# A change to a kernel

A Trainium2 kernel in raw Bass. Each change is traced through the code before it is run; then its result is given, and at the end why.

## The inputs

From the reference program:

~~~python
D_MODEL = 1024
BATCH = 1
SEQ = 512
DEPTH = 1
MEM_LEN = 256
A_HEADS = 8
A_HEAD_DIM = 64
A_WIDTH = A_HEADS * A_HEAD_DIM
MOBA_BLOCK = 256
MOBA_TOPK = 3
Q_BLOCK = 128
G_HEADS = 4
G_WIDTH = D_MODEL - A_WIDTH
G_HEAD_V = G_WIDTH // G_HEADS
G_KEY_WIDTH = G_WIDTH // 2
G_HEAD_K = G_KEY_WIDTH // G_HEADS
G_GATE_RANK = 16
G_GATE_NORM = 16.0
G_CHUNK = 64
MIX_WIDTH = A_WIDTH + G_WIDTH
IN_SPLITS = (A_WIDTH, A_WIDTH, A_WIDTH, G_KEY_WIDTH, G_KEY_WIDTH, G_WIDTH, G_GATE_RANK, G_WIDTH)
IN_COLS = 3 * A_WIDTH + 2 * G_KEY_WIDTH + G_WIDTH + G_GATE_RANK + G_WIDTH
X_HEADS = 4
X_HEAD_DIM = D_MODEL // X_HEADS
D_FF = 4 * D_MODEL
RP_BUCKETS = 32
RP_MAX_DIST = 128
EPS = 1e-6
GMLP_WIDTH = 512
GMLP_GROUPS = 4
GMLP_GROUP_DIM = GMLP_WIDTH // GMLP_GROUPS
CHUNK = 128
ATTN_PATTERNS = ((128, 1), (512, 4), (2048, 16))
N_ATTN_GROUPS = len(ATTN_PATTERNS)
HEADS_PER_GROUP = 4
HEAD_DIM = 128
ATTN_GROUP_WIDTH = HEADS_PER_GROUP * HEAD_DIM
ROPE_DIM = HEAD_DIM // 4
def setup_inputs(seed=0):
    out = dict(first_inputs(seed))
    for name, value in second_inputs(seed + 1).items():
        if name != "x":
            out[name + "_2"] = value
    return out
def setup_inputs(seed=0):
    import zlib
    import numpy as np
    out = dict(_drawn_inputs(seed))
    spreads = {}
    factors = {'norm_xattn': 8.0,
     'norm_mem': 6.001,
     'b_gate_2': 8.0,
     'ln_v_bias_2': 5.854,
     'norm_mlp': 3.855}
    for name, (base, spread) in spreads.items():
        noise = np.random.default_rng([zlib.crc32(name.encode()), seed]).standard_normal(out[name].shape)
        drawn = base * np.exp(spread * noise) if base else spread * noise
        out[name] = __import__('jax').numpy.asarray(drawn.astype(out[name].dtype))
    for name, factor in factors.items():
        out[name] = (out[name] * factor).astype(out[name].dtype)
    return out
~~~

## The kernel

This version passes the check below. Parts that the changes do not touch are left out, as marked.

~~~python
import math
from contextlib import ExitStack
from itertools import chain
import numpy as np
import concourse.bass as bass
from concourse import mybir
F32 = mybir.dt.float32
F32R = mybir.dt.float32r
I32 = mybir.dt.int32
ACT = mybir.ActivationFunctionType
ALU = mybir.AluOpType
AX = mybir.AxisListType
P = 128
T = 512
TT = T // P
D = 1024
KC = D // P
M = 256
MT = M // P
A_HEADS, A_DIM = 8, 64
G_HEADS, G_DK, G_DV, G_RANK = 4, 64, 128, 16
# ... lines 22 to 25 left out
B_HEADS, B_DIM = 4, 128
PATTERNS = 3
RADIUS = 64
ROPE_DIM = 32
# ... lines 30 to 35 left out
NEAR = 2 * P
# ... lines 37 to 74 left out
INTO = ("q1", (0, 0), "q6", "q5", "q7", (0, 1), (1, 0))
# ... lines 76 to 83 left out
        self.kind, self.banks, self.fill = kind, banks, fill
        self.n, self.h, self.p = n, h, p
        self.out, self.major, self.src, self.dst = out, major, src, dst
        self.rows, self.half, self.bank, self.blk, self.mid = rows, half, bank, blk, mid
        self.first, self.splits = first, splits
        self.ready, self.qk_ready, self.after = ready, qk_ready, after
        self.tiles, self.gains, self.chunks, self.row, self.row_n = tiles, gains, chunks, row, row_n
        self.of = of
        self.fused = fused
        self.units, self.tiles_free, self.held = units, tiles_free, held
        self.roped, self.packed, self.rstd, self.xn, self.hi, self.xrows, self.smax, self.merged = (
            roped, packed, rstd, xn, hi, xrows, smax, merged)
        self.part, self.sum_a, self.sq = part, sum_a, sq
        self.nth, self.halved, self.mode, self.made = nth, halved, mode, made
# ... lines 98 to 100 left out
class Schedule:
# ... lines 102 to 120 left out
    def count(self, name, n):
        c = [self.counts.get(name, 0), 0]
        self.counts[name] = c[0] + n
        if self.body is not None:
            self.open.append((c, ("count", name)))
        return c
    def add(self, kind, banks=(), counts=(), **more):
        fields = dict(more)
        for name, n in dict(counts).items():
            fields[name] = self.count(name, n)
        st = Step(kind, list(banks), [self.fill(b) for b in banks], **fields)
        (self.items if self.body is None else self.body).append(st)
        return st
# ... lines 134 to 176 left out
        elif kind in UNITS:
# ... lines 178 to 181 left out
        self.before = (list(self.fills), dict(self.counts), self.group, self.n_units, self.n_raw, self.n_down)
        self.again = [u.slot for u in self.coming]
    def end_loop(self):
# ... lines 185 to 194 left out
        more = self.turns - 1
# ... lines 196 to 209 left out
        self.loads.append((self.turns, self.body_loads))
        self.body, self.open = None, []
    def gemm(self, *args, **more):
# ... lines 213 to 219 stand in the diff
        self.coming = self.units_of(g + 1) if g + 1 < len(GROUPS) else []
        if self.body is not None and self.group == self.before[2] + 4:
            for u, slot in zip(self.coming, self.again):
                u.slot = slot
        steps = halves * banks
# ... lines 225 to 231 stand in the diff
            if by_tile:
                self.early_free = free
# ... lines 234 to 281 left out
    def products(self, dst, first=False):
# ... lines 283 to 289 left out
        place = {u.slot: j for j, u in enumerate(self.mine)}
        ends = []
        squared = self.count("sq", 0)
        sums = self.add("sums", counts={"sum_a": 4}, sq=squared, held=self.count("lo_a", 0)).sum_a
        held = self.count("lo_a", 7)
        for j in range(7):
            bank = 4 + 2 * (j % 2)
            banks = (bank, bank + 1)
            splits = []
            for u in self.coming:
                after = place.get(u.slot, -1)
# ... lines 301 to 306 left out
def at(count, turn, plus=0):
    value, growth = count
    if turn is None or growth == 0:
        return value + plus
    assert value + plus > 0
    return turn * growth + (value + plus)
SIDE = (4, 5, 6, 7)
# ... lines 314 to 320 stand in the diff
    s = Schedule()
    s.applied, s.scaled_at, s.rstd_at, s.gained = [None] * TT, [None] * TT, {}, {}
    s.turned, s.added = {}, {}
    def go(steps, n):
        for _ in range(n):
            next(steps, None)
# ... lines 327 to 331 left out
        st = s.add("scale", counts={"rstd": 1, "xn": 1}, src=src, n=tt)
        if tt == 0:
            s.scaled = st.xn
    def scale(src, tt, at_):
        scale_rms(src, tt, at_)
        scale_by(src, tt)
    def transposed(tiles, gains, dst, src, of=None):
        chunks = [4, 5, 6, 7, 0, 1, 2, 3] if src == "mix" else list(range(KC))
        st = s.add("turn", range(KC), {"hi": KC}, tiles=tiles, gains=gains, dst=dst, src=src, chunks=chunks,
                   ready=all_out() if src == "mix" else None, of=of)
        return [(chunks.index(c), st.fill[chunks.index(c)], 1) for c in range(KC)]
    def norm(gain, dst, tiles=TT, of=None):
        return transposed(tiles, [gain] * KC, dst, s.scaled, of)
# ... lines 345 to 353 left out
    def moments(mode, tt, yg=None):
        st = s.add("moments", (), {"rstd": 1}, mode=mode, n=tt, yg=yg, mean=s.added["mix" if mode == "mix" else (mode, tt)])
# ... lines 356 to 359 left out
        st = s.add("apply", (), counts, mode=mode, n=tt, rstd=[s.rstd_at[mode, tt], 0],
                   made=None if from_psum else [s.gained[mode, tt], 0], ready=s.gained[mode, tt] if from_psum else None)
# ... lines 362 to 366 left out
        st = s.add("again", (), {"rstd": 1, "sq_sum": 2}, n=tt, xrows=s.applied[tt], mean=s.added["again", tt])
        s.rstd_at["again", tt] = st.rstd[0]
    def gain(tt):
        st = s.add("gain", (), {"xn": 2}, n=tt, rstd=[s.rstd_at["again", tt], 0])
# ... lines 371 to 373 left out
        st = s.add("turn2", (b, b + 1), mode=mode, n=tt, xn=s.scaled_at[tt])
        s.turned[tt] = st
        return filled_by(st)
    def turned(tt, sides=(0, 1), lowered_too=True):
# ... lines 378 to 381 left out
    def lowered(tt, sides=(0, 1)):
# ... lines 383 to 385 left out
        for tt in range(TT):
            go(steps, 1)
            work(tt)
    def ready():
        return [(b, s.fills_of(b), 0) for b in range(4)]
    def all_out():
        return [(b, s.fills_of(b), 0) for b in range(8)]
    def filled_by(st):
        return [(b, f, 1) for b, f in zip(st.banks, st.fill)]
    def run_mlp(dst, after_last, last):
        def up(after=None):
# ... lines 397 to 400 left out
        sums = s.count("sum_a", 4)
# ... lines 402 to 412 left out
        up(after="fold")
        after_last()
        steps = s.bank_steps("add", "tok", "parts", rows=4, halves=2, dst=dst)
# ... lines 416 to 419 left out
        last(s.bank_steps("add", "tok", "act", rows=4, halves=2, dst=dst, by_tile=True))
    for tt in range(TT):
# ... lines 422 to 429 left out
    steps = s.bank_steps("vg", "tok", "act")
    go(steps, 1)
    s.add("gate", (5, 6), qk_ready=qk_ready)
    go(steps, 2)
    last = len(LEVELS)
# ... lines 435 to 441 stand in the diff
        go(steps, 0 if n == 0 else 1 if n in (1, last - 1) else 2)
        s.levels[n] = s.add("level", SIDE[n % 2 * 2:n % 2 * 2 + 2], n=n, ready=all_out())
# ... lines 444 to 447 left out
    go(steps, 1)
# ... lines 449 to 475 stand in the diff
    s.gemm("qx", "T", "act", ready=act_ready, blk=0)
    half_done = ready()
    steps = s.bank_steps("qx", "T", "act", blk=1)
# ... lines 479 to 488 left out
    xo = s.ahead(s.bank_steps("add", "tok", "mid", dst="x", blk=0, in_parts=True))
# ... lines 490 to 504 left out
    tile_by_tile(s.bank_steps("add", "tok", "mid", dst="x", blk=1), lambda tt: scale("x", tt, "evac"))
# ... lines 506 to 509 left out
    def project(p, halved=None, of=None):
        for dst in ("q", "k"):
# ... lines 512 to 515 left out
        for tt in range(TT):
# ... lines 517 to 532 left out
        of = []
# ... lines 534 to 550 left out
        steps = project(p + 1) if p + 1 < PATTERNS else s.bank_steps("v", "tok", "act")
        qk = s.add("bt_qk", qk_banks(0), {"smax": 1}, h=0, p=p, roped=mine)
# ... lines 553 to 566 left out
    steps = s.bank_steps("u", "T", "act")
# ... lines 568 to 573 left out
    steps = s.bank_steps("gate", "T", "act", blk=0)
    go(steps, 4)
    steps = s.bank_steps("gate", "T", "act", blk=1)
# ... lines 577 to 589 left out
    first = list(s.bank_steps("mix", "tok", "act", ready=merged_ready, blk=0))
    guard("mix", ("sq_mix", first[-1].yg), (4, 8), EPS)
    steps, turned_at = s.bank_steps("mix", "tok", "act", blk=1), []
    for tt in range(TT):
        st = next(steps)
# ... lines 595 to 610 left out
    of = []
# ... lines 612 to 618 left out
        for tt in range(TT):
# ... lines 620 to 628 left out
def two_blocks(nc, a, out):
    s = make_schedule()
    with ExitStack() as ctx:
        def sem(name):
            return ctx.enter_context(nc.semaphore(name))
        slab_bytes = 212800 + 8 * 1024
        base = -(-nc.sbuf_base // 64) * 64
        ctx.enter_context(nc.sbuf_tensor("slab", [P, slab_bytes], mybir.dt.uint8, align_bytes=64))
        top = [0]
        KB = 1024
# ... lines 639 to 644 left out
        def place(name, where, shape, dtype=F32, skip=0):
            return nc.alloc_sbuf_tensor_at(name, [P] + shape, dtype, offset=base + region[where] + skip)
# ... lines 647 to 651 left out
        act_hi = place("act_hi", "act", [KC, T], F32R)
        act_lo = place("act_lo", "act", [KC, T], F32R, 16 * KB)
        mid_hi = [place(f"mid_hi{n}", "mid", [4, T], F32R, 16 * KB * n) for n in range(2)]
        mid_lo = [place(f"mid_lo{n}", "mid", [4, T], F32R, 16 * KB * n + 8 * KB) for n in range(2)]
# ... lines 656 to 663 left out
        ident = const("ident", [P])
        cols = const("cols", [NCOLS])
        row = const("row", [D])
# ... lines 667 to 674 left out
        near = const("near", [A_HEADS, NEAR])
# ... lines 676 to 679 left out
        nmax = const("nmax", [A_HEADS, TT])
        den = const("den", [A_HEADS, TT])
        rden = const("rden", [A_HEADS, TT])
# ... lines 683 to 698 left out
        vstat = const("vstat", [TT, 6])
        vmean = const("vmean", [TT, 2])
# ... lines 701 to 710 stand in the diff
        vg = place("vg", "mid", [TT, 4 * P], skip=8 * KB)
        sg = place("sg", "mid", [TT, 4 * P], skip=16 * KB)
        va = place("va", "mid", [TT, 4 * P], skip=24 * KB)
# ... lines 714 to 720 stand in the diff
        ex_g = place("ex_g", "x", [2, T], skip=4 * KB)
        lev = [place(f"lev{n}", "x", [2, T], skip=(8 + 4 * n) * KB) for n in range(2)]
        near_back = place("near_back", "u", [A_HEADS, NEAR])
        a_own = place("a_own", "v", [2, TT, 2, P])
        a_far = place("a_far", "x", [2, len(PAIRS), 2, P], skip=4 * KB)
        q_far = place("q_far", "u", [2, T])
        k_far = place("k_far", "u", [2, T], skip=4 * KB)
# ... lines 728 to 738 stand in the diff
        pt_x = [place(f"pt_x{h}", spot(h)[0], [MT, T], skip=(spot(h)[1] + 8) * KB) for h in range(X_HEADS)]
        sq = place("sq", "v", [4, T])
        s1, s2, s3, s4 = (place(name, "u", [2, 2 * P], skip=2 * n * KB) for n, name in enumerate(("s1", "s2", "s3", "s4")))
# ... lines 742 to 750 left out
        sums = {dst: place(f"sums_{dst}", where, [4, 2, 512]) for dst, where in (("x", "y"), ("y", "x"))}
# ... lines 752 to 760 left out
        p_b = lambda st: (p_band if st.p == 0 else p_own)[st.h % 2]
        pt_band, pt_own = slot("pt_band", 4, [n_band], 8 * n_band), slot("pt_own", 4, [n_own], 8 * n_own)
        pt_b = lambda st: pt_band if st.p == 0 else pt_own
# ... lines 764 to 774 left out
        psum = ctx.enter_context(nc.psum_tensor("banks", [P, 8, 512], F32))
# ... lines 776 to 779 left out
        bank_done = [sem(f"bank_done{b}") for b in range(8)]
        bank_free = [sem(f"bank_free{b}") for b in range(8)]
# ... lines 782 to 785 left out
        hi_made = sem("hi_made")
# ... lines 787 to 793 left out
        xn_made = sem("xn_made")
        x_rows = sem("x_rows")
        x_in = [sem(f"x_in{tt}") for tt in range(TT)]
        mem_in, cols_in, const_in, glr_in, table_in = (sem(n) for n in ("mem_in", "cols_in", "const_in", "glr_in", "table_in"))
        glr_hi, glr_lo, gate_abs, gate_log, cum_made = (sem(n) for n in ("glr_hi", "glr_lo", "gate_abs", "gate_log", "cum_made"))
        pad_made, lev_diff, lev_exp, lev_made, far_exp, far_made, far_diff, own_clear = (
# ... lines 800 to 806 stand in the diff
        mirror_in = sem("mirror_in")
# ... lines 808 to 824 left out
        def wait(eng, s_, value):
            if not isinstance(value, int) or value > 0:
                eng.wait_ge(s_, value)
# ... lines 828 to 841 left out
        def wait_ready(eng, ready, turn):
            for b, count, plus in ready:
                wait(eng, bank_free[b], at(count, turn, plus))
# ... lines 845 to 853 left out
        def col(name, n=0, rows=P):
            return cols[0:rows, COLS[name] + n:COLS[name] + n + 1]
# ... lines 856 to 861 left out
        def each(ap, n):
            return ap.unsqueeze(2).broadcast_to([ap.shape[0], ap.shape[1], n])
# ... lines 864 to 897 left out
        def blocks_of(p):
            return BAND if p == 0 else OWN
        block = ctx.enter_context(nc.Block())
# ... lines 901 to 946 left out
        def _(pe):
# ... lines 948 to 955 left out
            def begin(bank, count, turn):
                wait(pe, bank_free[bank], at(count, turn))
# ... lines 958 to 1034 left out
            def handle(st, turn):
# ... lines 1036 to 1062 left out
                elif k == "flip":
                    pe.wait_ge(mirror_in, 16)
                    pe.wait_ge(near_in, 16)
                    for n in range(4):
                        begin(SIDE[n], st.fill[n], turn)
# ... lines 1068 to 1091 stand in the diff
                    begin(4, st.fill[0], turn)
                    pe.wait_ge(glr_lo, 1)
# ... lines 1094 to 1097 left out
                elif k == "gate":
                    wait(pe, bank_free[4], at(s.glr.fill[0], None, 1))
# ... lines 1100 to 1153 left out
                elif k == "glaout":
                    for i in range(TT):
# ... lines 1156 to 1159 left out
                        for h in range(G_HEADS):
                            for j in range(i + 1):
                                lhs = a_own[:, h % 2, i, h // 2, :] if j == i else a_far[:, h % 2, PAIRS.index((j, i)), h // 2, :]
# ... lines 1163 to 1181 stand in the diff
                        if n % 4 == 0:
                            begin(b, st.fill[n // 4], turn)
# ... lines 1184 to 1268 left out
        def _(act):
            step = [0]
            def then(ins):
                step[0] += 1
                ins.then_inc(act_step, 1)
                act.wait_ge(act_step, step[0])
# ... lines 1275 to 1346 left out
            def handle(st, turn):
# ... lines 1348 to 1417 left out
                elif k == "again":
                    tt = st.n
                    halves = [sumsq[:, tt:tt + 1], sumsq[:, 12 + tt:13 + tt]]
                    for half in range(2):
                        act.wait_ge(x_rows, at(st.xrows, turn, half + 1))
                        part = slice(512 * half, 512 * half + 512)
# ... lines 1424 to 1428 left out
                    act.activation(rstd[:, 4 + tt:5 + tt], lnv[:, 4 + tt:5 + tt], ACT.Exp, scale=-0.5).then_inc(rstd_made, 1)
                elif k == "turned":
                    g = st.half
                    b = st.of.banks[g]
                    act.wait_ge(bank_done[b], at(st.of.fill[g], turn, 1))
                    act.activation(act_hi[:, 4 * g:4 * g + 4, st.n * P:st.n * P + P], psum[:, b, :].rearrange("q (c t) -> q c t", c=4),
                                   ACT.Copy).then_inc(hi_made, 1)
                elif k == "turn":
                    act.wait_ge(cols_in, 32)
# ... lines 1438 to 1447 stand in the diff
                        act.activation(ex_g[:, pair, :], psum[:, 5 + pair, :], ACT.Abs, bias=col("b_gate", pair)
# ... lines 1449 to 1451 left out
                    act.activation(ex_g[:], ex_g[:], ACT.Ln, bias=1.0).then_inc(gate_log, 1)
                    for n in range(2):
                        act.wait_ge(lev_diff, 2 * n + 2)
                        act.activation(ex_g[:], ex_g[:], ACT.Exp, scale=1.0 / G_NORM).then_inc(lev_exp, 1)
                elif k == "flip":
                    for n in range(0, 4, 2):
                        act.wait_ge(bank_done[SIDE[n]], at(st.fill[n], turn, 1))
# ... lines 1459 to 1465 left out
                elif k == "farprep":
# ... lines 1467 to 1471 left out
                    act.activation(k_far[:], k_far[:], ACT.Exp, scale=1.0 / G_NORM).then_inc(far_exp, 1)
                elif k == "far":
                    for n in range(0, len(PAIRS), 2):
                        b = SIDE[n % 4]
                        act.wait_ge(bank_done[b], at(st.fill[n], turn, 1))
                        act.activation(a_far[:, n % 2, n - n % 2:n - n % 2 + 2].rearrange("q t c i -> q (t c i)"), psum[:, b, :], ACT.Copy).then_inc(bank_free[b], 1)
# ... lines 1478 to 1498 stand in the diff
                        act.activation(dst[:, 4 * part * P:4 * part * P + w], psum[:, b, 0:w], ACT.Copy).then_inc(bank_free[b], 1)
                elif k == "ca_qk":
                    act.wait_ge(smax, at(st.smax, turn, 1))
                    for tt in range(TT):
                        b = st.banks[tt // 2]
                        ins = act.activation(p_x[st.h][:, tt, :], psum[:, b, tt % 2 * M:tt % 2 * M + M], ACT.Exp,
                                             bias=nmax[:, st.h, tt:tt + 1], accum_out=den[:, st.h, tt:tt + 1])
                        if tt % 2:
                            ins.then_inc(bank_free[b], 1)
# ... lines 1508 to 1516 left out
                elif k == "bt_qk":
                    blocks = blocks_of(st.p)
# ... lines 1519 to 1551 left out
        def _(dve):
            step = [0]
            def then(ins):
                step[0] += 1
                ins.then_inc(dve_step, 1)
                dve.wait_ge(dve_step, step[0])
# ... lines 1558 to 1623 left out
            def handle(st, turn):
# ... lines 1625 to 1691 left out
                elif k == "guard":
                    signal, count = st.made
# ... lines 1694 to 1696 left out
                elif k == "gain":
# ... lines 1698 to 1700 left out
                    for half in range(2):
                        part = slice(512 * half, 512 * half + 512)
                        dve.scalar_tensor_tensor(y[:, tt, part], x[:, tt, part], rstd[:, 4 + tt:5 + tt], row3[:, part], ALU.mult, ALU.mult
                                                 ).then_inc(xn_made, 1)
                elif k == "lowered":
                    g = st.half
                    b = st.of.banks[g]
                    dve.wait_ge(hi_made, at(st.made, turn, 1))
                    part = (slice(None), slice(4 * g, 4 * g + 4), slice(st.n * P, st.n * P + P))
                    dve.tensor_tensor(act_lo[part], psum[:, b, :].rearrange("q (c t) -> q c t", c=4), act_hi[part], ALU.subtract
                                      ).then_inc(bank_free[b], 1)
                elif k == "turn":
# ... lines 1713 to 1725 stand in the diff
                    dve.tensor_copy(glr_t[:], psum[0:G_RANK, 4, :]).then_inc(bank_free[4], 1)
                elif k == "gate":
                    for pair in range(2):
                        dve.wait_ge(gate_abs, pair + 1)
                        ins = dve.tensor_scalar(lev[0][:, pair, :], psum[:, 5 + pair, :], col("b_gate", pair), 0.0, ALU.add, ALU.min)
                        ins.then_inc(bank_free[5 + pair], 1)
                    dve.wait_ge(gate_log, 1)
                    for pair in range(2):
                        dve.wait_ge(bank_free[5 + pair], at(st.fill[pair], turn, 1))
                    then(dve.tensor_tensor(lev[0][:], lev[0][:], ex_g[:], ALU.subtract))
                    for pair in range(2):
                        for tt in range(TT):
                            part = slice(tt * P, tt * P + P)
                            ins = dve.tensor_tensor_scan(cum[:, pair, part], lev[0][:, pair, part], lev[0][:, pair, part], 0.0,
# ... lines 1740 to 1781 left out
                elif k == "farmid":
                    dve.wait_ge(lev_diff, 2 * len(LEVELS))
                    dve.wait_ge(far_made, 2)
                    for pair in range(2):
# ... lines 1786 to 1789 left out
                        dve.tensor_scalar(q_mid[:, pair, 2, :], q_far[:, pair, 3 * P:4 * P], decay[:, pair, 2:3],
                                          decay[:, pair, 1:2], ALU.mult, ALU.mult).then_inc(far_made, 1)
# ... lines 1792 to 1796 left out
                elif k == "glaout":
                    for i in range(TT):
                        dve.wait_ge(sq_g, i + 1)
# ... lines 1800 to 1831 stand in the diff
                    b = st.banks[0]
                    dve.tensor_reduce(nmax[:, st.h, :], psum[:, b:b + 2, :].rearrange("q b (t m) -> q (b t) m", t=2), AX.X, ALU.max,
                                      negate=True).then_inc(smax, 1)
# ... lines 1835 to 1837 left out
                    dve.tensor_tensor(p_x[st.h][:], p_x[st.h][:], each(rden[:, st.h, :], M), ALU.mult).then_inc(px_made, 1)
# ... lines 1839 to 1937 left out
        def _(pool):
# ... lines 1939 to 1949 left out
            def handle(st, turn):
# ... lines 1951 to 1980 left out
                elif k == "gemm":
                    if st.out == "merge":
                        b = st.bank
                        pool.wait_ge(hi_made, at(st.hi, turn, 1))
                        pool.tensor_tensor(act_lo[:, 4 * st.half + b, :], gate[st.half][:, b, :], act_hi[:, 4 * st.half + b, :],
                                           ALU.subtract).then_inc(bank_free[b], 1)
# ... lines 1987 to 1989 left out
                        level(n, st)
# ... lines 1991 to 1996 stand in the diff
                    pool.dma_start(bias_dram, bias_row[0:A_HEADS, :]).then_inc(bias_out, 16)
                    pool.wait_ge(bias_out, 16)
                    toeplitz = bass.AP(tensor=bias_dram.tensor, offset=0, ap=[[1, P], [REL, A_HEADS], [1, NEAR]])
                    pool.dma_start(near_back[:], toeplitz).then_inc(near_in, 16)
# ... lines 2001 to 2009 stand in the diff
                elif k == "load2":
# ... lines 2011 to 2106 left out
    half = ROPE_DIM // 2
# ... lines 2108 to 2125 left out
    tiles = []
    for name, r0, rows, c0, n in GROUPS:
# ... lines 2128 to 2133 left out
    a["weights"] = np.concatenate(tiles)
# ... lines 2135 to 2154 left out
~~~

## The check

Each version is built for the chip and then run in the instruction-level simulator with its race detector on. The run must end, and the outputs must be finite and agree with the reference within bounds. A version can fail by a data race, a semaphore race, a deadlock, NaN or inf, wrong values, a read of memory that it has not written, or a refusal by the build. The simulator fills memory that was never written with NaN and refuses most reads of bytes that still belong to an earlier tile.

## Change 1, to the kernel above

~~~diff
--- before.py
+++ after.py
@@ -213,7 +213,7 @@
         for _ in self.bank_steps(*args, **more):
             pass
     def bank_steps(self, out, major, src, rows=KC, banks=4, halves=1, ready=None, blk=0, mid=None, dst=None, p=None,
-             after=None, fused=False, pairs=False, by_tile=False, halved=None, of=None, in_parts=False):
+             after=None, fused=False, pairs=False, by_tile=False, halved=None, of=None, in_parts=False, banks_at=None):
         g, together = self.group, []
         self.group += 1
         self.mine = self.coming
@@ -225,7 +225,7 @@
         free = [] if g == 0 else [(b, self.fills_of(b)) for b in ((3, 5) if pairs else (self.last_bank,))]
         for i in range(steps):
             half, b = divmod(i, banks) if not by_tile else (i % 2, i // 2)
-            bank = b if not by_tile else 2 * (b % 2) + half
+            bank = 2 * (b % 2) + half if by_tile else banks_at[b] if banks_at else b
             if pairs and i == 0 and seven(g + 1) and g + 1 not in self.loaded:
                 self.add("tsum", held=self.cell(self.coming[0].load, "down"))
             splits_lo = None
@@ -314,7 +314,8 @@
 CAUSAL = [(i, k) for i in range(TT) for k in range(i + 1)]
 BAND = [(i, k) for i in range(TT) for k in range(max(0, i - 1), min(TT, i + 2))]
 OWN = [(i, i) for i in range(TT)]
-ROW_PLACES = [(3, 0, 0, True), (2, 1, 0, False), (0, 1, 3 * P, True), (1, 2, 0, True)]
+SCORES = (3, 4, 5, 6, 7)
+SCORE_PLACES = [(0, 3, 0, 0), (1, 3, 2, 0), (0, 2, 1, 0), (1, 2, 3, 0), (0, 1, 4, 0), (1, 0, 3, 3 * P), (0, 0, 1, 3 * P), (1, 1, 4, 2 * P)]
 BAND_PLACES = [(1, 0, 0, True), (2, 1, 0, True), (0, 2, 0, False), (3, 2, 2 * P, True)]
 PAIRS = [(j, i) for i in range(TT) for j in range(i)]
 def make_schedule():
@@ -435,7 +436,7 @@
     s.levels = {last: s.add("level", SIDE, n=last, qk_ready=qk_ready)}
     go(steps, 4)
     steps = chain(s.bank_steps("rg", "tok", "act"), s.bank_steps("qa", "T", "act"), s.bank_steps("ka", "T", "act"),
-                  s.bank_steps("va", "tok", "act"))
+                  s.bank_steps("va", "tok", "act", banks_at=(0, 1, 2, 0)))
     go(steps, 2)
     near_ready = filled_by(s.add("flip", SIDE))
     for n in range(last):
@@ -449,27 +450,43 @@
     s.add("far", [SIDE[n % 4] for n in range(len(PAIRS))])
     go(steps, 1)
     s.add("glaout", SIDE)
-    go(steps, 1)
-    qk = [s.add("sa_qk", (0, 1, 2), {"smax": 4}, h=0, ready=near_ready + ready())]
-    go(steps, 16)
-    qk.append(s.add("sa_qk", (4, 5, 6), {"smax": 4}, h=1))
-    t = [s.add("sa_t", qk[h].banks, h=h, ready=filled_by(qk[h])) for h in range(2)]
     for tt in range(MT):
         scale("mem", tt, "mem")
-    for h in range(2):
-        s.add("sa_pv", ((7, 3)[h],), h=h, ready=filled_by(t[h]))
-    mem_ready = norm("norm_mem", "memT", MT)
-    steps = chain(s.bank_steps("kx", "T", "memT", ready=mem_ready, blk=0), s.bank_steps("kx", "T", "memT", blk=1),
+    go(steps, 1)
+    scored, turned_p, values = [], [], []
+    def scores(p):
+        scored.append(s.add("sa_qk", SCORES, {"smax": 7}, n=p, ready=near_ready if p == 0 else None))
+    def shares(p):
+        s.add("sa_scale", n=p, ready=filled_by(scored[p]))
+    def weights(p):
+        turned_p.append(s.add("sa_t", SCORES, n=p, held=s.count("shares_t", 2)))
+    def heads(p):
+        values.append(s.add("sa_pv", (2,), {"hi": 1}, n=p, ready=filled_by(turned_p[p])))
+    def mem_turn(chunks, banks):
+        st = s.add("mem_turn", banks, {"hi": len(chunks)}, chunks=chunks, xn=s.scaled)
+        return [(st.banks[n // 2], st.fill[n // 2], 1) for n in range(len(chunks))]
+    scores(0)
+    go(steps, 16)
+    shares(0)
+    mem_ready = mem_turn(range(6), (0, 1, 2))
+    weights(0)
+    mem_ready += mem_turn(range(6, KC), (0,))
+    steps = chain(s.bank_steps("kx", "T", "memT", ready=mem_ready, blk=0, banks_at=(0, 1, 0, 1)),
+                  s.bank_steps("kx", "T", "memT", blk=1, banks_at=(0, 1, 0, 1)),
                   s.bank_steps("vx", "tok", "memT", banks=2, blk=0), s.bank_steps("vx", "tok", "memT", banks=2, blk=1))
-    for h in range(2, A_HEADS):
-        qk = s.add("sa_qk", (4, 5, 6), {"smax": 4}, h=h)
+    for p in range(1, A_HEADS // 2):
+        scores(p)
+        heads(p - 1)
+        go(steps, 2 if p < 3 else 1)
+        shares(p)
         go(steps, 1)
-        t = s.add("sa_t", (4, 5, 6), h=h, ready=filled_by(qk))
+        weights(p)
         go(steps, 1)
-        s.add("sa_pv", (7,), h=h, ready=filled_by(t))
+    s.add("reload", ready=filled_by(turned_p[-1]))
+    heads(p)
+    st = s.add("og_turn", (4, 5, 6, 7), {"hi": 4})
+    mix_ready = [(2, values[n].fill[0], 1) for n in range(4)] + filled_by(st)
     go(steps, 16)
-    s.add("reload", ready=ready())
-    mix_ready = transposed(TT, [None] * 4 + ["g_norm"] * 4, "mid", "mix")
     s.gemm("add", "tok", "mid", ready=mix_ready, dst="x", blk=0, after="x_back")
     tile_by_tile(s.bank_steps("add", "tok", "mid", dst="x", blk=1), lambda tt: scale("x", tt, "evac"))
     act_ready = norm("norm_xattn", "act")
@@ -701,10 +718,10 @@
         ws_t = place("ws_t", "const", [4, P], skip=cat[0])
         bs_row = place("bs_row", "const", [4, P], skip=cat[0] + 2 * KB)
         assert cat[0] + 4 * KB <= 23 * KB
-        mem = place("mem_tok", "v", [MT, D])
+        mem = place("mem_tok", "more", [MT, D])
         memn = place("mem_n", "u", [MT, D])
-        mem_hi = place("mem_hi", "x", [KC, M], F32R)
-        mem_lo = place("mem_lo", "x", [KC, M], F32R, 8 * KB)
+        mem_hi = place("mem_hi", "act", [KC, M], F32R)
+        mem_lo = place("mem_lo", "act", [KC, M], F32R, 8 * KB)
         kx = place("kx", "v", [KC, M])
         vx = place("vx", "u", [MT, D])
         qk_g = place("qk_g", "mid", [4, T])
@@ -714,7 +731,6 @@
         g_hi = place("g_hi", "mid", [KC, P], F32R, 16 * KB)
         g_lo = place("g_lo", "mid", [KC, P], F32R, 20 * KB)
         g_raw = place("g_raw", "mid", [KC, G_RANK], skip=24 * KB)
-        og = place("og", "mid", [TT, 4 * P])
         qa = place("qa", "y", [4, T])
         ka = place("ka", "y", [4, T], skip=8 * KB)
         cum = place("cum", "x", [2, T])
@@ -728,11 +744,8 @@
         q_mid = place("q_mid", "x", [2, 3, P])
         square_g = nc.alloc_sbuf_tensor_at("square_g", [P, 2, T], F32, offset=base + region["const"] + phase)
         n_causal = len(CAUSAL) * P
-        p_even, p_odd = (place(f"p_a{n}", "act", [n_causal], skip=n * 4 * n_causal) for n in range(2))
-        p_first = place("p_first", "x", [n_causal])
-        p_a = lambda h: p_first if h == 0 else (p_even, p_odd)[h % 2]
-        pt_a = [place(f"pt_a{n}", "act", [n_causal], skip=(2 + n) * 4 * n_causal) for n in range(2)]
-        o_a = place("o_a", "act", [TT, 4 * P], skip=24 * KB)
+        p_a = [place(f"p_a{h}", *(("x", [n_causal], F32, 4 * n_causal * h) if h < 3 else ("more", [n_causal]))) for h in range(4)]
+        pt_a = place("pt_a", "act", [2 * n_causal], skip=16 * KB)
         qx = place("qx", "y", [KC, T])
         spot = lambda h: ("mid", 16 + 4 * h) if h < 2 else ("act", 4 * (h - 2))
         p_x = [place(f"p_x{h}", spot(n)[0], [TT, M], skip=spot(n)[1] * KB) for h, n in enumerate((0, 1, 0, 3))]
@@ -800,7 +813,7 @@
             sem(n) for n in ("pad_made", "lev_diff", "lev_exp", "lev_made", "far_exp", "far_made", "far_diff", "own_clear"))
         sq_g, ss_g, rstd_g = sem("sq_g"), sem("ss_g"), sem("rstd_g")
         sig_made = sem("sig_made")
-        smax = sem("smax")
+        smax, shares_made = sem("smax"), sem("shares_made")
         px_made = sem("px_made")
         bias_out, near_in = sem("bias_out"), sem("near_in")
         bias_made = sem("bias_made")
@@ -1068,24 +1081,15 @@
                         pe.matmul(psum[:, SIDE[n], :], mirror[:], near_back[:, 2 * n:2 * n + 2, :].rearrange("q h j -> q (h j)"),
                                   start=True, stop=True).then_inc(bank_done[SIDE[n]], 1)
                 elif k == "turn":
-                    if st.src == "mix":
-                        wait_ready(pe, st.ready, turn)
-                        order = [(n, tt) for n in range(KC) for tt in range(st.tiles)]
-                    else:
-                        order = [(n, tt) for tt in range(st.tiles) for n in range(KC)]
-                    for n, tt in order:
+                    for n, tt in [(n, tt) for tt in range(st.tiles) for n in range(KC)]:
                         if st.of == "opening" and n == 0:
                             warm((20, 5, 5, 5)[tt])
                         c = st.chunks[n]
                         if tt == 0:
                             begin(n, st.fill[n], turn)
-                        if st.src == "mix":
-                            src = o_a[:, tt, c * P:c * P + P] if c < 4 else og[:, tt, (c - 4) * P:(c - 3) * P]
-                        else:
-                            if n == 0:
-                                pe.wait_ge(xn_made, at(st.src, turn, tt + 1))
-                            src = (y if st.tiles == TT else memn)[:, tt, c * P:c * P + P]
-                        mm = pe.transpose(psum[:, n, tt * P:tt * P + P], src, ident[:])
+                        if n == 0:
+                            pe.wait_ge(xn_made, at(st.src, turn, tt + 1))
+                        mm = pe.transpose(psum[:, n, tt * P:tt * P + P], y[:, tt, c * P:c * P + P], ident[:])
                         if tt == st.tiles - 1:
                             mm.then_inc(bank_done[n], 1)
                 elif k == "glr":
@@ -1163,19 +1167,56 @@
                                 mm = pe.matmul(psum[:, b, h * P:h * P + P], lhs, vg[:, j, h * P:h * P + P],
                                                start=(j == 0), stop=(j == i))
                         mm.then_inc(bank_done[b], 1)
+                elif k == "mem_turn":
+                    pe.wait_ge(xn_made, at(st.xn, turn, MT))
+                    for n, c in enumerate(st.chunks):
+                        b = st.banks[n // 2]
+                        if n % 2 == 0:
+                            begin(b, st.fill[n // 2], turn)
+                        for tt in range(MT):
+                            mm = pe.transpose(psum[:, b, n % 2 * M + tt * P:n % 2 * M + tt * P + P], memn[:, tt, c * P:c * P + P], ident[:])
+                        if n % 2 == 1:
+                            mm.then_inc(bank_done[b], 1)
+                elif k == "og_turn":
+                    for c, b in enumerate(st.banks):
+                        begin(b, st.fill[c], turn)
+                        for tt in range(TT):
+                            mm = pe.transpose(psum[:, b, tt * P:tt * P + P], sg[:, tt, c * P:c * P + P], ident[:])
+                        mm.then_inc(bank_done[b], 1)
                 elif k == "sa_qk":
-                    rows, pair = slice(64 * (st.h % 2), 64 * (st.h % 2) + 64), st.h // 2
-                    for i, n, c0, ends in ROW_PLACES:
-                        b = st.banks[n]
-                        if c0 == 0:
-                            begin(b, st.fill[n], turn)
-                        mm = pe.matmul(psum[:, b, c0:c0 + P * (i + 1)], qa[rows, pair, i * P:i * P + P],
-                                       ka[rows, pair, 0:P * (i + 1)], start=True, stop=True)
-                        if ends:
+                    for n, b in enumerate(st.banks):
+                        begin(b, st.fill[n], turn)
+                    for n, (head, i, bank, c0) in enumerate(SCORE_PLACES):
+                        rows, b = slice(64 * head, 64 * head + 64), st.banks[bank]
+                        mm = pe.matmul(psum[:, b, c0:c0 + P * (i + 1)], qa[rows, st.n, i * P:i * P + P], ka[rows, st.n, 0:P * (i + 1)],
+                                       start=True, stop=True)
+                        if all(places[2] != bank for places in SCORE_PLACES[n + 1:]):
                             mm.then_inc(bank_done[b], 1)
-                elif k in ("sa_t", "bt_t"):
-                    blocks = CAUSAL if k == "sa_t" else blocks_of(st.p)
-                    src = p_a(st.h) if k == "sa_t" else p_b(st)
+                elif k == "sa_t":
+                    for n in range(2 * len(CAUSAL)):
+                        head, block = divmod(n, len(CAUSAL))
+                        b = st.banks[n // 4]
+                        if block == 0:
+                            pe.wait_ge(shares_made, at(st.held, turn, head + 1))
+                        if n % 4 == 0:
+                            begin(b, st.fill[n // 4], turn)
+                        mm = pe.transpose(psum[:, b, n % 4 * P:n % 4 * P + P], p_a[(2 * st.n + head) % 4][:, block * P:block * P + P], ident[:])
+                        if n % 4 == 3:
+                            mm.then_inc(bank_done[b], 1)
+                elif k == "sa_pv":
+                    b = st.banks[0]
+                    begin(b, st.fill[0], turn)
+                    wait_ready(pe, st.ready, turn)
+                    for i in range(TT):
+                        for j in range(i + 1):
+                            n = CAUSAL.index((i, j))
+                            for head in range(2):
+                                at_head = (2 * st.n + head) * A_DIM
+                                mm = pe.matmul(psum[64 * head:64 * head + 64, b, i * P:i * P + P], va[:, j, at_head:at_head + A_DIM],
+                                               pt_a[:, (10 * head + n) * P:(10 * head + n + 1) * P], start=(j == 0), stop=(j == i))
+                    mm.then_inc(bank_done[b], 1)
+                elif k == "bt_t":
+                    blocks, src = blocks_of(st.p), p_b(st)
                     wait_ready(pe, st.ready, turn)
                     for n in range(len(blocks)):
                         b = st.banks[n // 4]
@@ -1438,10 +1479,7 @@
                     for n_c, c in enumerate(st.chunks):
                         b, n = n_c, P * st.tiles
                         wait(act, bank_done[b], at(st.fill[n_c], turn, 1))
-                        hi = {"act": act_hi, "memT": mem_hi}[st.dst][:, c, :] if st.dst != "mid" else mid_hi[c // 4][:, c % 4, :]
-                        gain = st.gains[c]
-                        scale = 1.0 if gain is None else col(gain, 0 if gain == "g_norm" else c)
-                        act.activation(hi, psum[:, b, 0:n], ACT.Copy, scale=scale).then_inc(hi_made, 1)
+                        act.activation(act_hi[:, c, :], psum[:, b, 0:n], ACT.Copy, scale=col(st.gains[c], c)).then_inc(hi_made, 1)
                 elif k == "gate":
                     for pair in range(2):
                         act.wait_ge(bank_done[5 + pair], at(st.fill[pair], turn, 1))
@@ -1478,21 +1516,41 @@
                 elif k == "glaout":
                     for i in range(TT):
                         act.wait_ge(bank_done[SIDE[i]], at(st.fill[i], turn, 1))
-                        wait(act, ss_g, i - 1)
+                        if i >= 2:
+                            act.wait_ge(bank_free[SIDE[i - 2]], at(st.fill[i - 2], turn, 1))
                         act.activation(square_g[:, i % 2, :], psum[:, SIDE[i], :], ACT.Square).then_inc(sq_g, 1)
                         act.wait_ge(ss_g, i + 1)
                         rms(slice(4 * i, 4 * i + 4), G_DV, rstd_g)
+                elif k == "mem_turn":
+                    act.wait_ge(cols_in, 32)
+                    for n, c in enumerate(st.chunks):
+                        b = st.banks[n // 2]
+                        act.wait_ge(bank_done[b], at(st.fill[n // 2], turn, 1))
+                        act.activation(mem_hi[:, c, :], psum[:, b, n % 2 * M:n % 2 * M + M], ACT.Copy, scale=col("norm_mem", c)).then_inc(hi_made, 1)
+                elif k == "og_turn":
+                    for c, b in enumerate(st.banks):
+                        act.wait_ge(bank_done[b], at(st.fill[c], turn, 1))
+                    for c, b in enumerate(st.banks):
+                        act.activation(mid_hi[1][:, c, :], psum[:, b, :], ACT.Copy, scale=col("g_norm")).then_inc(hi_made, 1)
                 elif k == "sa_qk":
-                    for order, (i, b_n, c0, ends) in enumerate(ROW_PLACES):
-                        act.wait_ge(smax, at(st.smax, turn, order + 1 if ends else order + 2))
-                        n, b = CAUSAL.index((i, 0)), st.banks[b_n]
-                        ins = act.activation(p_a(st.h)[:, n * P:(n + i + 1) * P], psum[:, b, c0:c0 + P * (i + 1)], ACT.Exp,
-                                             bias=nmax[:, st.h, i:i + 1], accum_out=den[:, st.h, i:i + 1])
-                        if ends:
+                    for head, i, bank, c0, upto in ((0, 3, 0, 0, 1), (1, 3, 2, 0, 2), (0, 2, 1, 0, 4), (0, 0, 1, 3 * P, 4),
+                                                    (1, 2, 3, 0, 6), (1, 0, 3, 3 * P, 6), (0, 1, 4, 0, 7), (1, 1, 4, 2 * P, 7)):
+                        act.wait_ge(smax, at(st.smax, turn, upto))
+                        n, b, h = CAUSAL.index((i, 0)), st.banks[bank], 2 * st.n + head
+                        ins = act.activation(p_a[h % 4][:, n * P:(n + i + 1) * P], psum[:, b, c0:c0 + P * (i + 1)], ACT.Exp,
+                                             bias=nmax[:, h, i:i + 1], accum_out=den[:, h, i:i + 1])
+                        if i == 3 or c0 > 0:
                             ins.then_inc(bank_free[b], 1)
-                elif k in ("sa_t", "bt_t"):
-                    dst = pt_a[st.h % 2] if k == "sa_t" else pt_b(st)
-                    n = len(CAUSAL if k == "sa_t" else blocks_of(st.p))
+                elif k == "sa_t":
+                    for g, b in enumerate(st.banks):
+                        act.wait_ge(bank_done[b], at(st.fill[g], turn, 1))
+                        act.activation(pt_a[:, 512 * g:512 * g + 512], psum[:, b, :], ACT.Copy).then_inc(bank_free[b], 1)
+                elif k == "sa_pv":
+                    act.wait_ge(bank_done[2], at(st.fill[0], turn, 1))
+                    act.activation(mid_hi[0][:, st.n, :], psum[:, 2, :], ACT.Copy).then_inc(hi_made, 1)
+                elif k == "bt_t":
+                    dst = pt_b(st)
+                    n = len(blocks_of(st.p))
                     for part in range(0, (n + 3) // 4, 2):
                         w, b = min(4, n - 4 * part) * P, st.banks[part]
                         act.wait_ge(bank_done[b], at(st.fill[part], turn, 1))
@@ -1713,13 +1771,8 @@
                     for n_c, c in enumerate(st.chunks):
                         b, n = n_c, P * st.tiles
                         dve.wait_ge(hi_made, at(st.hi, turn, n_c + 1))
-                        if st.dst == "mid":
-                            hi, lo = mid_hi[c // 4][:, c % 4, :], mid_lo[c // 4][:, c % 4, :]
-                        else:
-                            hi, lo = [t_[:, c, :] for t_ in {"act": (act_hi, act_lo), "memT": (mem_hi, mem_lo)}[st.dst]]
-                        gain = st.gains[c]
-                        scale = 1.0 if gain is None else col(gain, 0 if gain == "g_norm" else c)
-                        dve.scalar_tensor_tensor(lo, psum[:, b, 0:n], scale, hi, ALU.mult, ALU.subtract).then_inc(bank_free[b], 1)
+                        dve.scalar_tensor_tensor(act_lo[:, c, :], psum[:, b, 0:n], col(st.gains[c], c), act_hi[:, c, :], ALU.mult,
+                                                 ALU.subtract).then_inc(bank_free[b], 1)
                 elif k == "glr":
                     dve.wait_ge(bank_done[4], at(st.fill[0], turn, 1))
                     dve.wait_ge(bias_out, 16)
@@ -1800,32 +1853,57 @@
                         dve.tensor_reduce(sumsq[:, 4 * i:4 * i + 4], square_g[:, i % 2, :].rearrange("q (h e) -> q h e", h=G_HEADS),
                                           AX.X, ALU.add).then_inc(ss_g, 1)
                         dve.wait_ge(rstd_g, i + 1)
-                        v = og[:, i, :].rearrange("q (h e) -> q h e", h=G_HEADS)
-                        then(dve.tensor_tensor(v, psum[:, SIDE[i], :].rearrange("q (h e) -> q h e", h=G_HEADS),
+                        v = square_g[:, i % 2, :]
+                        then(dve.tensor_tensor(v.rearrange("q (h e) -> q h e", h=G_HEADS),
+                                               psum[:, SIDE[i], :].rearrange("q (h e) -> q h e", h=G_HEADS),
                                                each(rstd[:, 4 * i:4 * i + 4], G_DV), ALU.mult))
-                        dve.tensor_tensor(og[:, i, :], og[:, i, :], sg[:, i, :], ALU.mult).then_inc(bank_free[SIDE[i]], 1)
+                        dve.tensor_tensor(sg[:, i, :], v, sg[:, i, :], ALU.mult).then_inc(bank_free[SIDE[i]], 1)
+                elif k == "mem_turn":
+                    for n, c in enumerate(st.chunks):
+                        b = st.banks[n // 2]
+                        dve.wait_ge(hi_made, at(st.hi, turn, n + 1))
+                        ins = dve.scalar_tensor_tensor(mem_lo[:, c, :], psum[:, b, n % 2 * M:n % 2 * M + M], col("norm_mem", c), mem_hi[:, c, :],
+                                                       ALU.mult, ALU.subtract)
+                        if n % 2 == 1:
+                            ins.then_inc(bank_free[b], 1)
+                elif k == "og_turn":
+                    for c, b in enumerate(st.banks):
+                        dve.wait_ge(hi_made, at(st.hi, turn, c + 1))
+                        dve.scalar_tensor_tensor(mid_lo[1][:, c, :], psum[:, b, :], col("g_norm"), mid_hi[1][:, c, :], ALU.mult, ALU.subtract
+                                                 ).then_inc(bank_free[b], 1)
                 elif k == "sa_qk":
-                    if st.h == 0:
+                    if st.ready is not None:
                         wait_ready(dve, st.ready, turn)
-                    for i, b_n, c0, ends in ROW_PLACES:
-                        b, end = st.banks[b_n], c0 + P * (i + 1)
-                        dve.wait_ge(bank_done[b], at(st.fill[b_n], turn, 1))
+                    for head, i, bank, c0 in ((0, 3, 0, 0), (1, 3, 2, 0), (0, 2, 1, 0), (0, 0, 1, 3 * P), (1, 2, 3, 0), (1, 0, 3, 3 * P)):
+                        b, end, h = st.banks[bank], c0 + P * (i + 1), 2 * st.n + head
+                        dve.wait_ge(bank_done[b], at(st.fill[bank], turn, 1))
                         n = min(P * (i + 1), NEAR)
-                        then(dve.tensor_tensor(psum[:, b, end - n:end], psum[:, b, end - n:end], near[:, st.h, NEAR - n:NEAR], ALU.add))
-                        dve.tensor_reduce(nmax[:, st.h, i:i + 1], psum[:, b, c0:end], AX.X, ALU.max, negate=True).then_inc(smax, 1)
-                elif k in ("sa_t", "bt_t"):
-                    dst = pt_a[st.h % 2] if k == "sa_t" else pt_b(st)
-                    if k == "sa_t" or st.p == 0:
+                        then(dve.tensor_tensor(psum[:, b, end - n:end], psum[:, b, end - n:end], near[:, h, NEAR - n:NEAR], ALU.add))
+                        dve.tensor_reduce(nmax[:, h, i:i + 1], psum[:, b, c0:end], AX.X, ALU.max, negate=True).then_inc(smax, 1)
+                    b, both = st.banks[4], slice(2 * st.n, 2 * st.n + 2)
+                    dve.wait_ge(bank_done[b], at(st.fill[4], turn, 1))
+                    pair = psum[:, b, :].rearrange("q (h k) -> q h k", h=2)
+                    then(dve.tensor_tensor(pair, pair, near[:, both, :], ALU.add))
+                    dve.tensor_reduce(nmax[:, both, 1], pair, AX.X, ALU.max, negate=True).then_inc(smax, 1)
+                elif k == "sa_scale":
+                    both = slice(2 * st.n, 2 * st.n + 2)
+                    wait_ready(dve, st.ready, turn)
+                    then(dve.reciprocal(rden[:, both, :], den[:, both, :]))
+                    for h in (2 * st.n, 2 * st.n + 1):
+                        for i in range(TT):
+                            n = CAUSAL.index((i, 0))
+                            part = p_a[h % 4][:, n * P:(n + i + 1) * P]
+                            ins = dve.tensor_scalar(part, part, rden[:, h, i:i + 1], None, ALU.mult)
+                        ins.then_inc(shares_made, 1)
+                elif k == "sa_pv":
+                    dve.wait_ge(hi_made, at(st.hi, turn, 1))
+                    dve.tensor_tensor(mid_lo[0][:, st.n, :], psum[:, 2, :], mid_hi[0][:, st.n, :], ALU.subtract).then_inc(bank_free[2], 1)
+                elif k == "bt_t":
+                    dst = pt_b(st)
+                    if st.p == 0:
                         b = st.banks[1]
                         dve.wait_ge(bank_done[b], at(st.fill[1], turn, 1))
                         dve.tensor_copy(dst[:, 4 * P:8 * P], psum[:, b, :]).then_inc(bank_free[b], 1)
-                elif k == "sa_pv":
-                    then(dve.reciprocal(rden[:, st.h, :], den[:, st.h, :]))
-                    b = st.banks[0]
-                    dve.wait_ge(bank_done[b], at(st.fill[0], turn, 1))
-                    dve.tensor_tensor(o_a[:, :, st.h * A_DIM:st.h * A_DIM + A_DIM],
-                                      psum[:, b, 0:TT * A_DIM].rearrange("q (t d) -> q t d", t=TT),
-                                      each(rden[:, st.h, :], A_DIM), ALU.mult).then_inc(bank_free[b], 1)
                 elif k == "ca_qk":
                     for n in range(2):
                         dve.wait_ge(bank_done[st.banks[n]], at(st.fill[n], turn, 1))
@@ -1991,6 +2069,7 @@
                 elif k == "relbias":
                     pool.wait_ge(lo_w, 4)
                     pool.dma_start(lvl_mask[:], a["lvl_mask"]).then_inc(const_in, 16)
+                    pool.dma_start(mem[:], a["mem"].rearrange("(t p) d -> p t d", p=P)).then_inc(mem_in, 16)
                     load_row([("norm_final", 0, D)])
                     pool.wait_ge(bias_made, 1)
                     pool.wait_ge(bank_free[4], at(st.fill[0], turn, 1))
@@ -2001,9 +2080,6 @@
                 elif k == "level":
                     if st.n + 2 < len(LEVELS):
                         level(st.n + 2, st)
-                elif k == "glaout":
-                    wait_ready(pool, [(b, st.fill[n], 1) for n, b in enumerate(SIDE)], turn)
-                    pool.dma_start(mem[:], a["mem"].rearrange("(t p) d -> p t d", p=P)).then_inc(mem_in, 16)
                 elif k == "reload":
                     wait_ready(pool, st.ready, turn)
                     pool.dma_start(x[:], a["x"].rearrange("(t p) d -> p t d", p=P)).then_inc(x_back, 16)
~~~

### Trace

1. The diff, in order.
- `bank_steps` gains `banks_at`, so a gemm need not use PSUM banks 0 to 3 in order.
- `SCORES`/`SCORE_PLACES` put two heads' scores into banks 3 to 7.
- `make_schedule`: `va` in banks (0,1,2,0); new steps `sa_scale`, `mem_turn`, `og_turn`; pairs of heads; `reload` waits on the last `sa_t`.
- Places: `mem` to "more", `mem_hi`/`mem_lo` to "act", `og` and `o_a` gone, four `p_a`, one `pt_a`.
- New semaphore `shares_made`.
- PE, ACT and DVE handlers for the new steps; `glaout` now works in `square_g` and `sg`.
- Pool: the `mem` load moves to `relbias`.

2. Score layout. Index 0 holds (0,3) in columns 0-511 and index 2 holds (1,3). Index 1 holds (0,2) in 0-383 and (0,0) in 384-511, and index 3 the same for head 1. Index 4 holds (0,1) in 0-255 and (1,1) in 256-511. Nothing overlaps, and each bank's `bank_done` comes from its last place.

3. Do two row tiles meet in bank 7? (0,1) uses rows 0-63 and (1,1) rows 64-127. Between them stand (1,0) and (0,0), and (0,0) uses the row tile of (0,1). Matmuls start in program order by the Trainium skill's TensorE page, so (1,1) starts only after (0,0), which must follow (0,1) on the same rows. This is close, but it does not show a collision.

4. `smax` for pair 0. DVE raises it to 1 (0,3), 2 (1,3), 3 and 4 (bank 4), 5 and 6 (bank 6), 7 (bank 7). ACT waits for 1, 2, 4, 4, 6, 6, 7, 7, so it enters each bank only after DVE's last access there. `bank_free` rises at `i == 3 or c0 > 0`, which is (0,3), (1,3), (0,0), (1,0), (1,1): five banks, once each. Closed. Pair 3 adds 21 to each value.

5. Do `qa`/`ka` reach PE? Pair 0 depends on an earlier begin of bank 0 by `va` step 0. Bank 3 gets no `va` step, but `scores` begins bank 3 itself, which covers pair 3. Begins of banks 1 and 2 cover the others. How many steps precede `scores(0)` depends partly on left-out lines, but that position is the old one.

6. `shares_made`: `held` is 0, 2, 4, 6. PE waits for held+1 and held+2, and `sa_scale` raises it once per head. `sa_scale` waits on all five freed banks, so `den` and `p_a` are complete. 20 blocks fill exactly five banks.

7. Buffer reuse. `p_a` takes 5120 B each; three end at 15360 B in "x", inside 16384 B. `a_far` (x from 4 KB) is read by PE in `glaout`, ahead of the scores. `p_a[3]` covers the start of `mem`; its first write is in `scores(1)`, after ACT waited on `mem_turn` transposes, which followed `xn_made`. `pt_a` is 10240 B at act+16 KB. It is rewritten for pair p after `bank_done` of `sa_t(p)`, and PE issued `sa_pv(p-1)` before that. Closed.

8. `mem_hi`/`mem_lo` overwrite `act_hi` (0 to 16 KB). All `va` steps are issued by `go(steps, 16)` before `mem_turn`, and ACT waits on a later PE increment. Closed. Other users of "more" are left out.

9. `glaout`: DVE overwrites `square_g[:, i % 2]` after `rstd_g`, and ACT at i=2 waits for `bank_free[SIDE[0]]`, raised by DVE's last read of that half. i=3 waits likewise on SIDE[1]. Closed.

10. `og_turn`: `mid_hi[1]` is mid 16-24 KB, the bytes of `sg`. ACT has a first loop over all four `bank_done` before it writes, so every transpose has read. `mid_lo[1]` covers `va`, whose last reader `heads(3)` precedes `og_turn` on PE. Each chunk has its own bank, so ACT on bank 5 and DVE on bank 4 are apart. Closed.

11. `sa_pv`: head 0 writes partitions 0-63 and head 1 64-127 of bank 2. The start flag clears only the quadrants written, so interleaved heads do not harm each other, and successive i are sequential. The result is d by token, with chunk n holding heads 2n and 2n+1, matching the old column order. ACT then DVE are ordered by `hi_made`.

12. `reload` waits until ACT has emptied pair 3's `sa_t` banks, so PE no longer reads `p_a` in "x". Closed.

13. `mem_turn`. Chunks n=0 and n=1 share bank 0: `b = st.banks[n // 2]`, columns `n % 2 * M`. Old `turn` gave every chunk its own bank. ACT loops `act.wait_ge(bank_done[b], ...)` and then `act.activation(mem_hi[:, c, :], psum[:, b, ...]).then_inc(hi_made, 1)`. DVE waits `hi_made` at n+1 and reads the same bank. May both be in bank 0 at once?
 - n=0: ACT reads columns 0-255, and `hi_made` becomes hi+1.
 - DVE n=0 is released and reads bank 0, columns 0-255, partitions 0-127.
 - ACT n=1 waits only for `bank_done[0]`, already met. It reads bank 0, columns 256-511, partitions 0-127.
 - No wait separates these two. `bank_free[0]` rises only after DVE's n=1, and ACT never waits on it here.
 Middle trip: n=2 and n=3 in bank 1 repeat this. Last: chunks 6 and 7 in bank 0 repeat it again.

14. Does disjoint data save it? The Trainium skill's PSUM page says two different engines on one bank and 32-partition quadrant collide even at disjoint columns, a ScalarE read with a VectorE read included. `og_turn` (one bank per chunk) and `sa_qk` (waits up to 4 and 6) avoid exactly that; `mem_turn` does not.

15. Deadlock: in each new step that uses PE, PE feeds DVE or ACT, and every wait in the new steps points to an earlier item or to earlier work of the same item. `hi` counts 6, 2, 1 per pair and 4 agree with the increments. No cycle shows.

16. Weighing: the unordered ACT and DVE reads of one bank in `mem_turn` occur four times on the printed lines, and DVE's release coincides with ACT's next instruction. Values and counts otherwise close. The forecast is a PSUM bank conflict; the remaining doubt is whether the check flags a pair of reads, and the unseen use of `bank` in the gemm handlers.

Verdict before the run: it fails with a data race (chance of passing: 36 in 100).

### Result

The version failed with a data race.

~~~text
PsumBankConflict: PSUM bank conflict (core 0): PE WRITE(banks) and the earlier PE WRITE(banks) both use PSUM bank 7, partitions 0-31, and nothing orders them: the earlier instruction is PE instruction #847 and engine PE is only synchronized with PE instructions through #818. PSUM collision: two Tensor Engine matmuls from different row tiles (stationary operands at SBUF partitions 0 and 64, tiling mode 64x128) write the same PSUM bank quadrant (partitions 0-127 and 0-127) without ordering. The PE array runs different row tiles of one tiling mode concurrently; on trn2 this is NRT error 1004 (PSUM_COLLISION) at 4 or more fp32 columns per matmul and silently wrong sums at 1-2 columns.
Prior Instruction I-1684 :  PE Matmult out=[dt.float32@banks_set+3584:[[4096, 128], [1, 256]]] in=[dt.float32@ka_112_set:[[2048, 64], [1, 256]], dt.float32@qa_111_set+128:[[2048, 64], [1, 128]]] start_tensor_calc=True stop_tensor_calc=True tile_size=(64, 128) tile_position=(0, 0) 
Current Instruction I-1687 :  PE Matmult out=[dt.float32@banks_set+3840:[[4096, 128], [1, 256]]] in=[dt.float32@ka_112_set+131072:[[2048, 64], [1, 256]], dt.float32@qa_111_set+131200:[[2048, 64], [1, 128]]] start_tensor_calc=True stop_tensor_calc=True tile_size=(64, 128) tile_position=(64, 0)  update:S[bank_done7]++1
~~~

## Trying a fix

The message names two matmuls into bank 7: I-1684, tile (0, 0), is place (0, 1, 4, 0), and I-1687, tile (64, 0), is (1, 1, 4, 2 * P). `SCORE_PLACES` sets this off by giving index 4 to both heads. Step 3 trusts program order, but queue order alone does not keep different row tiles out of one bank; PE is synchronized only through #818, before #847. Indices 0 to 3 hold one head each. Scores take 2 * 1280 columns, all five banks, so one must be shared; a repair must make PE wait for (0, 1) to complete before it issues (1, 1). A semaphore on that matmul does this and leaves `bank_done` counts alone. Step 13's fault in `mem_turn`, ACT and DVE together in one bank, also needs mending: DVE must wait for both chunks.

~~~diff
--- before.py
+++ after.py
@@ -814,5 +814,5 @@
         sq_g, ss_g, rstd_g = sem("sq_g"), sem("ss_g"), sem("rstd_g")
         sig_made = sem("sig_made")
-        smax, shares_made = sem("smax"), sem("shares_made")
+        smax, shares_made, first_head = sem("smax"), sem("shares_made"), sem("first_head")
         px_made = sem("px_made")
         bias_out, near_in = sem("bias_out"), sem("near_in")
@@ -1189,6 +1189,10 @@
                     for n, (head, i, bank, c0) in enumerate(SCORE_PLACES):
                         rows, b = slice(64 * head, 64 * head + 64), st.banks[bank]
+                        if bank == 4 and head == 1:
+                            pe.wait_ge(first_head, st.n + 1)
                         mm = pe.matmul(psum[:, b, c0:c0 + P * (i + 1)], qa[rows, st.n, i * P:i * P + P], ka[rows, st.n, 0:P * (i + 1)],
                                        start=True, stop=True)
+                        if bank == 4 and head == 0:
+                            mm.then_inc(first_head, 1)
                         if all(places[2] != bank for places in SCORE_PLACES[n + 1:]):
                             mm.then_inc(bank_done[b], 1)
@@ -1862,5 +1866,5 @@
                     for n, c in enumerate(st.chunks):
                         b = st.banks[n // 2]
-                        dve.wait_ge(hi_made, at(st.hi, turn, n + 1))
+                        dve.wait_ge(hi_made, at(st.hi, turn, n - n % 2 + 2))
                         ins = dve.scalar_tensor_tensor(mem_lo[:, c, :], psum[:, b, n % 2 * M:n % 2 * M + M], col("norm_mem", c), mem_hi[:, c, :],
                                                        ALU.mult, ALU.subtract)
~~~

`first_head` rises once per pair, and pairs 0 to 3 wait for 1 to 4 after issuing the matmul that raises it, so the two row tiles are ordered and no cycle arises. In `mem_turn` the waits become 2, 2, 4, 4, 6, 6, then 2, 2; ACT reaches each without DVE, since chunk counts are even. The risk is one more semaphore and a fault in reused bytes or left-out gemm code that the first stop hid. A pass is somewhat more likely than not. Chance of passing: 66 in 100.

The patched version passed the check.

The run confirms that the patched version passes the whole check; it was not run on a chip. The patch cures the fault with one completion wait per pair. It gives up the overlap of (1,1) with (0,1), and that of DVE on a first chunk with ACT on the second; (1,0) and (0,0) may still be in flight when (1,1) is issued. The `mem_turn` hunk was run only together with the `sa_qk` hunk, so whether the check flags that pair of reads is not proven.

## Why change 1 failed

The rule is in the message and in the Trainium skill's PSUM page: different row tiles may not access one bank at the same time, and software must synchronise them. Disjoint columns do not help. Before the change each `sa_qk` served one head, so one row tile, and the next head's `begin` waited on `bank_free`. The skill measured error 1004 at four or more columns. Neither version was run on a chip, so it is not shown whether (0,1) and (1,1) really overlap there with two matmuls between them.

The trace in hindsight. The predicted outcome was reached by a wrong cause: steps 13 and 14 named ACT and DVE in `mem_turn`, while the message names two PE writes in bank 7.

Step 3 had the right pair and dropped it. "(1,1) starts only after (0,0), which must follow (0,1)" gives start order. It does not give completion of (0,1) before (1,1), since one matmul's drain overlaps later fills.

Step 16's forecast of a PSUM bank conflict was right in kind and named the wrong pair of accesses. Its "Values and counts otherwise close" says nothing of ordering, so it does not cover step 3.

The `mem_turn` suspicion fits the printed waits: four shared-bank pairs, read against read, which the skill says collide. The failing run stopped elsewhere and does not settle it. In the patched version that overlap is gone, because DVE waits for both chunks of a bank before it reads either, so the passing run does not settle it either.

Steps 5 and 8 leaned on left-out lines.

To carry over. When a change puts several matmuls into one PSUM bank, list each matmul's stationary start partition and tiling mode beside its bank and quadrants. Two writes from different row tiles of one tiling mode into one bank and quadrant need a completion wait or an explicit drain between them, and other matmuls of that mode issued between them are no substitute.
